# A change to a kernel

A Trainium2 kernel in Tile for eight cores. Each change is traced through the code before it is run; then its result is given, and at the end why.

## The inputs

From the reference program:

~~~python
D_MODEL = 2048
BATCH = 1
SEQ = 256
DEPTH = 2
CHUNK = 64
Q_BLOCK = 128
EPS = 1e-6
N_BRANCH = 3
BRANCH_WIDTH = D_MODEL // 2
A_NOPE = 128
A_ROPE = 64
A_V = 128
A_HEADS = BRANCH_WIDTH // A_V
A_Q_RANK = D_MODEL // 4
A_KV_RANK = D_MODEL // 8
A_ROPE_THETA = 10000.0
B_DK = 64
B_DV = 128
B_HEADS = BRANCH_WIDTH // B_DV
B_ROT = B_DK // 4
B_ROPE_THETA = 500000.0
C_DH = 128
C_HEADS = BRANCH_WIDTH // C_DH
C_LEFT_CHUNKS = 8
C_BAND = (C_LEFT_CHUNKS + 1) * CHUNK
C_REL_MAX = 128
C_N_REL = (CHUNK - 1) + C_REL_MAX + 1
IN_SPLITS = (A_Q_RANK, A_KV_RANK, A_ROPE, BRANCH_WIDTH,
             B_HEADS * 2 * B_DK, B_HEADS * 2 * B_DK, B_HEADS * B_DV, BRANCH_WIDTH,
             C_HEADS * C_DH, C_HEADS * C_DH, C_HEADS * C_DH, BRANCH_WIDTH,
             N_BRANCH * D_MODEL)
D_IN = sum(IN_SPLITS)
SPLIT_POINTS = tuple(int(v) for v in np.cumsum(IN_SPLITS)[:-1])
kernel_name = "hybrid_mla_diff_chunkband_block"
_drawn_inputs = setup_float32
def setup_float32(seed: int = 0) -> dict:
    key = jax.random.key(0)
    ks = jax.random.split(key, 18)
    def nrm(k, shape, scale):
        return jax.random.normal(k, shape, jnp.float32) * scale
    def gain(k, shape):
        return 1.0 + 0.02 * jax.random.normal(k, shape, jnp.float32)
    return {
        "x": nrm(ks[0], (BATCH, SEQ, D_MODEL), 1.0),
        "g_pre": gain(ks[1], (DEPTH, D_MODEL)),
        "w_in": nrm(ks[2], (DEPTH, D_MODEL, D_IN), D_MODEL ** -0.5),
        "a_g_cq": gain(ks[3], (DEPTH, A_Q_RANK)),
        "a_g_ckv": gain(ks[4], (DEPTH, A_KV_RANK)),
        "a_w_uq": nrm(ks[5], (DEPTH, A_Q_RANK, A_HEADS * (A_NOPE + A_ROPE)), A_Q_RANK ** -0.5),
        "a_w_ukv": nrm(ks[6], (DEPTH, A_KV_RANK, A_HEADS * (A_NOPE + A_V)), A_KV_RANK ** -0.5),
        "a_g_q": gain(ks[7], (DEPTH, A_NOPE + A_ROPE)),
        "a_g_k": gain(ks[8], (DEPTH, A_NOPE + A_ROPE)),
        "b_g_q": gain(ks[9], (DEPTH, B_DK)),
        "b_g_k": gain(ks[10], (DEPTH, B_DK)),
        "b_lam": nrm(ks[11], (DEPTH, 4, B_DK), 0.1),
        "b_g_sub": gain(ks[12], (DEPTH, B_DV)),
        "c_g_q": gain(ks[13], (DEPTH, C_DH)),
        "c_g_k": gain(ks[14], (DEPTH, C_DH)),
        "c_rel_bias": nrm(ks[15], (DEPTH, C_HEADS, C_N_REL), 0.2),
        "w_branch": nrm(ks[16], (DEPTH, N_BRANCH, BRANCH_WIDTH, D_MODEL), BRANCH_WIDTH ** -0.5),
        "w_out": nrm(ks[17], (DEPTH, D_MODEL, D_MODEL), D_MODEL ** -0.5),
    }
def setup_float32(seed=0):
    import zlib
    import numpy as np
    out = dict(_drawn_inputs(seed))
    spreads = {}
    factors = {'g_pre': 3.761,
     'a_g_cq': 8.0,
     'a_g_ckv': 8.0,
     'a_g_q': 8.0,
     'a_g_k': 8.0,
     'b_g_q': 7.198,
     'b_g_k': 6.957,
     'b_g_sub': 8.0,
     'c_g_q': 8.0,
     'c_g_k': 8.0,
     'c_rel_bias': 4.613}
    for name, (base, spread) in spreads.items():
        noise = np.random.default_rng([zlib.crc32(name.encode()), seed]).standard_normal(out[name].shape)
        drawn = base * np.exp(spread * noise) if base else spread * noise
        out[name] = jnp.asarray(drawn.astype(out[name].dtype))
    for name, factor in factors.items():
        out[name] = (out[name] * factor).astype(out[name].dtype)
    return out
def setup_inputs():
    return {k: jnp.asarray(v).astype(jnp.bfloat16) for k, v in setup_float32(0).items()}
~~~

## The kernel

This version passes the check below. Parts that the changes do not touch are left out, as marked.

~~~python
# ... lines 1 to 4 stand in the diff
from concourse import mybir
BF = mybir.dt.bfloat16
F32 = mybir.dt.float32
FR = mybir.dt.float32r
F16 = mybir.dt.float16
I32 = mybir.dt.int32
ALU = mybir.AluOpType
ACTF = mybir.ActivationFunctionType
AX = mybir.AxisListType
EPS = 1e-6
NEG = -1e30
GROUPS = [list(range(8))]
# ... lines 17 to 29 left out
def _constants():
    bf = ml_dtypes.bfloat16
    tf = np.zeros((2, 128, 528), np.float32)
    tb = np.zeros((2, 128, 256), np.float32)
    cb, sb = _rope_table(16, 500000.0)
# ... lines 35 to 57 left out
    ca, sa = _rope_table(64, 10000.0)
# ... lines 59 to 62 left out
    cc = np.zeros((128, 1664), np.float32)
# ... lines 64 to 81 left out
def kernel(tc, ins, outs):
    nc = tc.nc
    out = outs[0]
    V, S, T, G, SP = nc.vector, nc.scalar, nc.tensor, nc.gpsimd, nc.sync
    mm = T.matmul
    def mmx(*a, **k):
        return T.matmul(*a, skip_group_check=True, **k)
    tfn, tbn, cfn, ccn = _constants()
    tf_d = nc.inline_tensor(tfn, "tcon_f")
    tb_d = nc.inline_tensor(tbn, "tcon_b")
    cf_d = nc.inline_tensor(cfn, "ccon_f")
    cc_d = nc.inline_tensor(ccn, "ccon_b")
    rel_d = nc.dram_tensor("rel_ext", [4, 384], BF)
    with tc.sbuf_pool(name="const", bufs=1) as cp, tc.sbuf_pool(name="wts", bufs=1) as wp, \
            tc.sbuf_pool(name="work", bufs=1) as kp, tc.psum_pool(name="ps", bufs=1) as pp:
# ... lines 97 to 103 stand in the diff
        x = ins["x"]
        xn = []
        xv = x[0].rearrange("(t p) n -> p t n", p=128)
        ccb = cp.tile([128, 1664], BF, name="ccb")
        SP.dma_start(out=ccb[:, 0:128], in_=cc_d[:, 0:128])
        for c in range(2):
# ... lines 110 to 115 left out
        SP.dma_start(out=gp[0:32, :], in_=ins["g_pre"].rearrange("l (k p) -> (l k) p", p=128))
        tabs = cp.tile([4, 192], BF, name="tabs")
        SP.dma_start(out=tabs[:], in_=ins["c_rel_bias"].rearrange("l h n -> (l h) n"))
# ... lines 119 to 137 left out
        pid = SP.partition_id()
        par = SP.snap(pid & 1)
        half = SP.snap(pid >> 1)
        bc_off = SP.snap(par * 4096 + half * 256)
        ident, flip = ccb[:, 0:128], ccb[:, 128:256]
        maskf = ccb[:, 512:768]
        maskq, maskk = ccb[:, 768:1024], ccb[:, 1024:1280]
        selq, selk = ccb[:, 1280:1408], ccb[:, 1408:1536]
        rotA = ccb[:, 384:512]
        w_in = ins["w_in"]
        W = [{}, {}]
        wvs = [w_in[l].rearrange("(k p) n -> p k n", p=128) for l in range(2)]
        def load_l(l):
            d, wv = W[l], wvs[l]
            t = wp.tile([128, 16, 128], BF, name="wL")
            G.memset(t[:, :, 104:128], 0.0)
            SP.dma_start(out=t[:, :, 0:64], in_=wv[:, :, bass.ds(pid * 64, 64)])
            SP.dma_start(out=t[:, :, 64:96], in_=wv[:, :, bass.ds(pid * 32 + 512, 32)])
            SP.dma_start(out=t[:, :, 96:104], in_=wv[:, :, bass.ds(pid * 8 + 768, 8)])
            d["L"] = [t]
        def load_qk(l):
            d, wv = W[l], wvs[l]
            d["Q"], d["K"] = [], []
            for c in range(4):
                ks = slice(c * 4, c * 4 + 4)
                for nm, s in (("Q", 0), ("K", 1)):
# ... lines 164 to 177 stand in the diff
        def load_u(l):
            d = W[l]
            t = wp.tile([128, 4, 256], BF, name="wUQ")
            V.memset(t[:, :, 128:256], 0.0)
            tr = wp.tile([128, 4, 192], BF, name="wUQr")
            for t_ in range(4):
                SP.dma_start(out=tr[:, t_, :], in_=ins["a_w_uq"][l].rearrange("(r t p) n -> t r p n", r=8, t=4)[t_])
            d["UQc"] = (t, tr)
            d["UQ"] = t
            t = wp.tile([128, 2, 256], BF, name="wUKV")
            for t_ in range(2):
                SP.dma_start(out=t[:, t_, :], in_=ins["a_w_ukv"][l].rearrange("(r t p) n -> t r p n", r=8, t=2)[t_])
            d["UKV"] = t
        def copy_u(l):
            t, tr = W[l]["UQc"]
# ... lines 193 to 214 stand in the diff
            for n in (1, 2, 0):
                t = wp.tile([128, 8, 256], BF, name=f"wB{n}")
                SP.dma_start(out=t[:], in_=ins["w_branch"][l, n].rearrange("(k p) n -> p k n", p=128))
                d["BR"][n] = t
            d["O"] = []
# ... lines 220 to 223 left out
        load_l(0)
        for a_ in names[4:]:
            load_param(SP, *a_)
        SP.dma_start(out=rel_d[:, :], in_=ext[:])
        load_qk(0)
        hk = rel_d[0:1, :]
# ... lines 230 to 237 stand in the diff
        G.dma_start(out=vec[0:2, 0:64], in_=ins["a_g_cq"][:, bass.ds(gid * 64, 64)])
        G.dma_start(out=vec[0:2, 64:96], in_=ins["a_g_ckv"][:, bass.ds(gid * 32, 32)])
        G.dma_start(out=vec[30:32, :], in_=ins["g_pre"][1:2, bass.ds(gid * 256, 256)].rearrange("o (c p) -> (o c) p", p=128))
        for a_ in names[0:4]:
            load_param(G, *a_)
        G.dma_start(out=ccb[:, 128:1664], in_=cc_d[:, 128:1664])
        tff = cp.tile([128, 528], F32, name="tff")
        G.dma_start(out=tff[:], in_=tf_d[bass.ds(gpar, 1), :, :].rearrange("o p n -> p (o n)"))
        tbb = cp.tile([128, 256], BF, name="tbb")
        G.dma_start(out=tbb[:], in_=tb_d[bass.ds(gpar, 1), :, :].rearrange("o p n -> p (o n)"))
        lamb = wk([128, 512], BF, "t1", 6)
        G.dma_start(out=lamb[:], in_=ins["b_lam"].rearrange("l f d -> (l f d)").partition_broadcast(128))
        cff = cp.tile([128, 640], F32, name="cff")
        G.dma_start(out=cff[:], in_=cf_d[:, :])
        xs = wk([128, 2, 256], BF, "t1", 6)
        G.dma_start(out=xs[:], in_=xv[:, :, bass.ds(gid * 256, 256)])
# ... lines 254 to 257 left out
        m01 = [tff[:, 514:515], tff[:, 515:516]]
        alpha, qsc = tff[:, 516:517], tff[:, 517:518]
# ... lines 260 to 262 left out
        epst = cp.tile([128, 1], F32, name="epst")
# ... lines 264 to 266 left out
        xg = [cp.tile([128, 8, 256], F16, name=f"xg{c}") for c in range(2)]
        xlo = [cp.tile([128, 8, 256], F16, name=f"xlo{c}", tag=f"exA{c}") for c in range(2)]
        stG = cp.tile([128, 8, 2], F32, name="stG")
# ... lines 270 to 273 left out
        stat0 = cp.tile([128, 2, 4], F32, name="stat0")
# ... lines 275 to 277 left out
        for tb in range(2):
# ... lines 279 to 288 left out
        for tb in range(2):
# ... lines 290 to 309 left out
            o128 = cp.tile([128, 128], FR, name="o128")
# ... lines 311 to 313 left out
            ones64F = cp.tile([128, 128], FR, name="ones64F")
# ... lines 315 to 342 left out
            Fb = cp.tile([128, 4, 256], BF, name="Fb")
# ... lines 344 to 365 left out
                V.tensor_scalar(tmp[:, 0:1], gcol("cq", l), flagC, None, op0=ALU.mult)
                V.scalar_tensor_tensor(gg[:, 4:5], gcol("bq", l), flagB, tmp[:, 0:1], op0=ALU.mult, op1=ALU.add)
                V.tensor_scalar(tmp[:, 1:2], gcol("ck", l), flagC, None, op0=ALU.mult)
# ... lines 369 to 391 left out
            layer_tables(0)
        def bc2(ap, n=2):
            return ap.unsqueeze(1).to_broadcast([128, n, 256])
        def v2(t, n=256):
            return t.rearrange("p (a b) -> p a b", b=n)
# ... lines 397 to 404 stand in the diff
            def xk(r, cb):
                return xg[cb][:, r, :]
            def wc(lst, r, cb):
                kb = 2 * r + cb
                per = 16 // len(lst)
                return lst[kb // per][:, kb % per]
            pair = l == 0
            wdt, wtag = (F32, "f") if pair else (F16, "h")
            last = {}
            def split(src, tag, p=slice(0, 128), n=512, dt=F16, eng=None):
                hi = wk([128, n], dt, tag + "h", 1)
                S.copy(hi[p, :], src)
                lo = wk([128, n], dt, {"qA": "q0l", "kA": "q1l"}.get(tag, tag + "l"), 1)
                last["v"] = V.tensor_tensor(lo[p, :], src, hi[p, :], op=ALU.subtract)
# ... lines 419 to 438 stand in the diff
            with tc.collective(replica_groups=GROUPS, shared_outs=[t[:] for t in latG], sems=np_) as cc:
# ... lines 440 to 522 stand in the diff
                zc = wk([128, 512], F32, "fzc", 2)
                V.tensor_scalar(zc[:, 0:n * 256], z[:, 0:n * 256], -40.0, None, op0=ALU.max)
                S.activation(zc[:, 0:n * 256], zc[:, 0:n * 256], ACTF.Exp, scale=-1.0)
                S.activation(zc[:, 0:n * 256], zc[:, 0:n * 256], ACTF.Ln, bias=onet[:])
                if dst is not None:
                    S.activation(dst, zc[:, 0:n * 256], ACTF.Exp, scale=-1.0)
# ... lines 529 to 626 stand in the diff
                V.tensor_tensor(krs[:], latG[0][:, 6, :], latG[1][:, 6, :], op=ALU.add)
                V.tensor_copy(krf[:], krs[:])
                krs = krs[:]
# ... lines 630 to 703 stand in the diff
                return gB[h % 2][:, 2 * (h // 2) + (n - 1), :]
            with tc.collective(replica_groups=GROUPS, shared_outs=[yG[0][:], yG[1][:]], sems=2) as cc:
                ninc = []
                def project(n, cb):
                    psY = (acc if cb == 0 else sm)("psY")
# ... lines 709 to 714 left out
                for cb in range(2):
                    ta, tb_ = project(1, cb), project(2, cb)
                    V.tensor_tensor(ta[:], ta[:], tb_[:], op=ALU.add)
                    part.append(ta)
                for cb in range(2):
                    t = project(0, cb)
                    yl = wk([128, 256], F16, f"yl{cb}", 1)
                    V.tensor_tensor(yl[:], part[cb][:], t[:], op=ALU.add)
# ... lines 723 to 728 stand in the diff
                for cb in range(2):
                    for ob in range(2):
                        for r in range(8):
                            mm(psOut[ob][:, 0:256], w["O"][cb][:, r, ob * 128:ob * 128 + 128], yG[cb][:, r, :], start=cb == 0 and r == 0, stop=cb == 1 and r == 7)
                x1 = cp.tile([128, 2, 256], F32, name="x1")
                sqx = wk([128, 2, 256], BF, "t1", 6)
                stS = wk([128, 2], F32, "stS", 1)
                with tc.collective(replica_groups=GROUPS, shared_outs=[xg[0][:], xg[1][:], stG[:]], sems=3) as cc:
                    ninc = []
                    for ob in range(2):
# ... lines 739 to 742 left out
                        ninc.append(cc.remote_dma_broadcast_einops(xg[ob][:], xl[:], remote_sem=cc.sems[ob], repeat="R p f -> S p R f"))
# ... lines 744 to 747 left out
                    for tb in range(2):
                        for ob in range(2):
                            mm(pst1[:, tb:tb + 1], sqx[:, ob, tb * 128:tb * 128 + 128], ones1[:], start=ob == 0, stop=ob == 1)
                    S.copy(stS[:], pst1[:, 0:2])
                    n2 = cc.remote_dma_broadcast_einops(stG[:], stS[:], remote_sem=cc.sems[2], repeat="R p f -> S p R f")
# ... lines 753 to 761 stand in the diff
                    ninc = []
                    for tb in range(2):
                        psF = acc("psF")
                        ts = slice(tb * 128, tb * 128 + 128)
                        for cb in range(2):
# ... lines 767 to 772 left out
                        ninc.append(cc.remote_dma_broadcast_einops(og[tb][:], ol[:], remote_sem=cc.sems[tb], repeat="R p f -> S p R f"))
                    for tb in range(2):
                        cc.wait_inc(cc.sems[tb], ninc[tb], acquire=[og[tb][:]])
                for tb in range(2):
                    (SP if tb else S).dma_start(out=out[0, tb * 128:tb * 128 + 128, :].rearrange("p (r f) -> p r f", r=8), in_=og[tb][:])
~~~

## The check

Each version is built for the chip and then run in the instruction-level simulator with its race detector on. The run must end, and the outputs must be finite and agree with the reference within bounds. A version can fail by a data race, a semaphore race, a deadlock, NaN or inf, wrong values, a read of memory that it has not written, or a refusal by the build. The simulator fills memory that was never written with NaN and refuses most reads of bytes that still belong to an earlier tile. Tile gives a tile its slot at its first write; tiles of one tag take their slots in the order in which the code first writes them, while other ready work may be reordered; a deadlock over slots is found when the kernel is built.

## Change 1, to the kernel above

~~~diff
--- before.py
+++ after.py
@@ -1,4 +1,5 @@
 import math
+from collections import deque
 import ml_dtypes
 import numpy as np
 import concourse.bass as bass
@@ -97,7 +98,9 @@
         def acc(name):
             return pp.tile([128, 512], F32, name=name, tag="acc", bufs=4)
         def sm(name):
-            return pp.tile([128, 512], F32, name=name, tag="sm", bufs=4)
+            return pp.tile([128, 512], F32, name=name, tag="sm", bufs=3)
+        def ob_(name):
+            return pp.tile([128, 512], F32, name=name, tag="ob", bufs=1)
         def wk(shape, dt, tag, bufs, name=None):
             return kp.tile(shape, dt, name=name or tag, tag=tag, bufs=bufs)
         S.preload_act_table_set("natural_log_exp_and_others")
@@ -164,14 +167,20 @@
                     t = wp.tile([128, 4, 256], BF, name=f"w{nm}{c}")
                     SP.dma_start(out=t[:], in_=wv[:, ks, bass.ds(bc_off + (1856 + 1024 * s), 256)])
                     d[nm].append(t)
-        def load_vz(l):
+        def load_v(l, ts=None):
             d, wv = W[l], wvs[l]
-            d["V"], d["Z"] = [], []
-            for nm, s in (("V", 2), ("Z", 3)):
-                for c in range(2):
-                    t = wp.tile([128, 8, 256], BF, name=f"w{nm}{c}")
-                    SP.dma_start(out=t[:], in_=wv[:, c * 8:c * 8 + 8, bass.ds(bc_off + (1856 + 1024 * s), 256)])
-                    d[nm].append(t)
+            d["V"] = []
+            for c in range(2):
+                t = ts[c] if ts else wp.tile([128, 8, 256], BF, name=f"wV{c}")
+                SP.dma_start(out=t[:], in_=wv[:, c * 8:c * 8 + 8, bass.ds(bc_off + (1856 + 2048), 256)])
+                d["V"].append(t)
+        def load_z(l):
+            d, wv = W[l], wvs[l]
+            d["Z"] = []
+            for c in range(2):
+                t = wp.tile([128, 8, 256], BF, name=f"wZ{c}")
+                SP.dma_start(out=t[:], in_=wv[:, c * 8:c * 8 + 8, bass.ds(bc_off + (1856 + 3072), 256)])
+                d["Z"].append(t)
             t = wp.tile([128, 16, 128], BF, name="wAZ")
             SP.dma_start(out=t[:], in_=wv[:, :, bass.ds(pid * 128 + 832, 128)])
             d["AZ"] = t
@@ -193,22 +202,24 @@
             V.tensor_copy(t[:, :, 0:128], tr[:, :, 0:128])
             for t_ in range(4):
                 V.tensor_copy(t[:, t_, 128:256].rearrange("p (a b) -> p a b", b=16)[:, :, 0:8], tr[:, t_, 128:192].rearrange("p (a b) -> p a b", b=8))
-        def gate_load(l):
-            for nm, tg in (("wG0", "wG0"), ("wG1", "wG1")):
-                t = wp.tile([128, 16, 256], BF, name=nm + "n", tag=tg)
+        def late_load(l):
+            ts = []
+            for nm in ("wV0", "wV1", "wG00", "wG01", "wG10", "wG11"):
+                t = wp.tile([128, 8, 256], BF, name=nm + "n", tag=nm)
                 V.tensor_copy(t[:, 0, 0:1], stG[:, 0, 0:1])
-                load_g(l, (int(nm[2]),), t)
+                ts.append(t)
+            load_v(l, ts[0:2])
+            load_g(l, 0, ts[2:4])
+            load_g(l, 1, ts[4:6])
             with tc.issue_after(W[l]["Gd"].ins):
                 load_o(l)
-        def load_g(l, ns, t=None):
+        def load_g(l, n, ts=None):
             d, wv = W[l], wvs[l]
-            d.setdefault("G", {})
-            for n in ns:
-                if t is None or n != ns[0]:
-                    t = wp.tile([128, 16, 256], BF, name=f"wG{n}", tag=f"wG{n % 2}")
-                for c in range(2):
-                    d["Gd"] = SP.dma_start(out=t[:, c * 8:c * 8 + 8], in_=wv[:, c * 8:c * 8 + 8, bass.ds(pid * 256 + (10048 + 2048 * n), 256)])
-                d["G"][n] = t
+            d.setdefault("G", {})[n] = []
+            for c in range(2):
+                t = ts[c] if ts else wp.tile([128, 8, 256], BF, name=f"wG{n}{c}", tag=f"wG{n}{c}" if n < 2 else f"wV{c}")
+                d["Gd"] = SP.dma_start(out=t[:], in_=wv[:, c * 8:c * 8 + 8, bass.ds(pid * 256 + (10048 + 2048 * n), 256)])
+                d["G"][n].append(t)
         def load_o(l):
             d = W[l]
             d["BR"] = [None] * 3
@@ -230,8 +241,10 @@
         hb = wk([128, 4, 256], BF, "ft", 2)
         SP.dma_start(out=hb[:], in_=bass.AP(tensor=hk.tensor, offset=0, ap=[[1, 128], [384, 4], [1, 256]]))
         load_u(0)
-        load_vz(0)
-        load_g(0, (0, 1))
+        load_v(0)
+        load_z(0)
+        load_g(0, 0)
+        load_g(0, 1)
         load_o(0)
         gid = G.partition_id()
         gpar = G.snap(gid & 1)
@@ -397,8 +410,9 @@
         yG = [cp.tile([128, 8, 256], F16, name=f"yG{c}", tag=f"xn{c}") for c in range(2)]
         gB = [cp.tile([128, 8, 256], F16, name=f"gB{c}", tag=f"exA{c}") for c in range(2)]
         gA = cp.tile([128, 8, 256], F16, name="gA")
-        stsum = cp.tile([128, 2], F32, name="stsum0")
-        V.reduce_sum(stsum[:], stat0[:], axis=AX.X)
+        stsum_ = cp.tile([128, 2], F32, name="stsum0")
+        V.reduce_sum(stsum_[:], stat0[:], axis=AX.X)
+        stsum = lambda: stsum_
         for l in range(2):
             w, k = W[l], lyr[l]
             korder = [(r, cb) for r in range(8) for cb in range(2)] if l == 0 else [(r, cb) for cb in range(2) for r in range(8)]
@@ -419,20 +433,61 @@
                 return [hi, lo]
             def terms(a, b):
                 return [(a[0], b[0])] + ([(a[0], b[1]), (a[1], b[0])] if pair else [])
-            psL, psQ, psK = acc("psL"), acc("psQ"), acc("psK")
+            region = tc.manual_schedule(engines={mybir.EngineType.PE, mybir.EngineType.DVE, mybir.EngineType.Activation})
+            region.__enter__()
             xs_ = [xg, xlo] if pair else [xg]
             np_ = len(xs_)
-            for i, (r, cb) in enumerate(korder):
-                for m_, xx in enumerate(xs_):
-                    last_l = mm(psL[:, 0:256], w["L"][0][:, 2 * r + cb, :], xx[cb][:, r, :], start=i == 0 and m_ == 0, stop=i == 15 and m_ == np_ - 1)
+            todo = deque()
+            def fill(n):
+                for _ in range(min(n, len(todo))):
+                    todo.popleft()()
+            def proj(ps_, cols, wget, xx_list, f_first=True):
+                out_ = []
+                for i, (r, cb) in enumerate(korder):
+                    for m_, xx in enumerate(xx_list):
+                        f, e = i == 0 and m_ == 0, i == 15 and m_ == len(xx_list) - 1
+                        for j, (pc, wcol) in enumerate(cols):
+                            def go(r=r, cb=cb, xx=xx, f=f, e=e, j=j, pc=pc, wcol=wcol):
+                                mmx(ps_()[:, pc:pc + 256], wget(r, cb)[:, wcol:wcol + 128], xx[cb][:, r, :], start=f and j == 0, stop=e)
+                            out_.append(go)
+                return out_
+            def lazy(alloc, name):
+                box = []
+                def get():
+                    if not box:
+                        box.append(alloc(name))
+                    return box[0]
+                return get
+            two = [(0, 0), (256, 128)]
+            psL, psQ, psK, psV = lazy(acc, "psL"), lazy(acc, "psQ"), lazy(acc, "psK"), lazy(acc, "psV")
+            psZ, psAZ = lazy(acc, "psZ"), lazy(acc, "psAZ")
+            gL = proj(psL, [(0, 0)], lambda r, cb: w["L"][0][:, 2 * r + cb, :], xs_)
+            gQ = proj(psQ, two, lambda r, cb: wc(w["Q"], r, cb), xs_)
+            gK = proj(psK, two, lambda r, cb: wc(w["K"], r, cb), xs_)
+            gZ = proj(psZ, two, lambda r, cb: wc(w["Z"], r, cb), [xg])
+            gAZ = proj(psAZ, [(0, 0)], lambda r, cb: w["AZ"][:, 2 * r + cb, :], [xg])
+            gV = []
+            for tb in range(2):
+                for i, (r, cb) in enumerate(korder):
+                    def go(tb=tb, i=i, r=r, cb=cb):
+                        mm(psV()[:, tb * 256:tb * 256 + 256], xk(r, cb)[:, tb * 128:tb * 128 + 128], wc(w["V"], r, cb), start=i == 0, stop=i == 15)
+                    gV.append(go)
+            psG = [lazy(acc, f"psG{n}") for n in range(3)]
+            gG = [proj(psG[n], two, lambda r, cb, n=n: wc(w["G"][n], r, cb), [xg]) for n in range(3)]
+            if l == 0:
+                todo.extend(gL + gQ)
+                fill(32 + 24)
+            else:
+                todo.extend(gL[0:8] + gQ[0:16] + gL[8:16] + gQ[16:32])
+                fill(8 + 16 + 8 + 6)
             sqL = wk([128, 256], FR, "t1", 6)
-            S.activation(sqL[:], psL[:, 0:256], ACTF.Square)
+            S.activation(sqL[:], psL()[:, 0:256], ACTF.Square)
             psSt = sm("psSt")
             mm(psSt[:, 0:256], selS[:], sqL[:], start=True, stop=True)
             stl = wk([128, 256], F32, "t1", 6)
             S.copy(stl[:], psSt[:, 0:256])
             latf = wk([128, 256], F32, "t1", 6) if pair else wk([128, 256], F16, "lat1", 1)
-            V.scalar_tensor_tensor(latf[:], psL[:, 0:256], k["glat"], stl[:], op0=ALU.mult, op1=ALU.add)
+            V.scalar_tensor_tensor(latf[:], psL()[:, 0:256], k["glat"], stl[:], op0=ALU.mult, op1=ALU.add)
             lsnd = split(latf[:], "lt", n=256, dt=BF) if pair else [latf]
             ldt = BF if pair else F16
             latG = [cp.tile([128, 7, 256], ldt, name=f"latG{l}{i}", tag=f"latG{i}") for i in range(np_)]
@@ -440,83 +495,86 @@
                 ninc = [cc.remote_dma_broadcast_einops(latG[i][:], lsnd[i][0:112, :], remote_sem=cc.sems[i], repeat="R (t p) f -> S (R p) t f", sizes={"t": 7, "p": 16}) for i in range(np_)]
                 for i in range(np_):
                     cc.wait_inc(cc.sems[i], ninc[i], acquire=[latG[i][:]])
-            with tc.issue_after(last_l.ins):
-                for i, (r, cb) in enumerate(korder):
-                    for m_, xx in enumerate(xs_):
-                        f, e = i == 0 and m_ == 0, i == 15 and m_ == np_ - 1
-                        for p_, lst in ((psQ, w["Q"]), (psK, w["K"])):
-                            for j in range(2):
-                                mmx(p_[:, j * 256:j * 256 + 256], wc(lst, r, cb)[:, j * 128:j * 128 + 128], xx[cb][:, r, :], start=f and j == 0, stop=e)
-            if l == 0:
-                load_l(1)
-                load_qk(1)
             st4 = wk([128, 4], F32, "st4", 1)
             w2 = wk([128, 2], F32, "w2", 1)
-            V.tensor_scalar(w2[:], stsum[:], 1.0 / 2048, EPS, op0=ALU.mult, op1=ALU.add)
+            V.tensor_scalar(w2[:], stsum()[:], 1.0 / 2048, EPS, op0=ALU.mult, op1=ALU.add)
             V.tensor_tensor(w2[:], w2[:], sc2[:], op=ALU.mult)
             V.tensor_scalar(st4[:, 2:4], w2[:], EPS, None, op0=ALU.mult)
             lnx = wk([128, 2], F32, "lnx", 1)
             S.activation(lnx[:], w2[:], ACTF.Ln)
             S.activation(st4[:, 0:2], lnx[:], ACTF.Exp, scale=-0.5)
             dg = wk([128, 4, 128], FR, "sq", 2)
-            psS = sm("psS")
             for i in range(4):
                 V.tensor_scalar(dg[:, i, :], identf, st4[:, i:i + 1], None, op0=ALU.mult)
+            fill(len(todo))
+            psS = sm("psS")
             mm(psS[:], onesF[:], dg[:].rearrange("p a b -> p (a b)"), start=True, stop=True)
             sxb = wk([128, 512], F32, "sxb", 1)
             S.copy(sxb[:], psS[:])
             rstdB, epsxB = sxb[:, 0:256], sxb[:, 256:512]
             epsxE = wk([128, 256], F32, "epsxE", 1)
-            V.tensor_scalar(epsxE[:], epsxB, EPS, None, op0=ALU.mult)
-            def qknorm(psq, ct, rt, which):
+            def qk1(psq, ct):
                 u = wk([128, 512], FR, "u", 2)
                 S.copy(u[:], psq[:])
                 sq = wk([128, 512], FR, "sq", 2)
                 S.activation(sq[:], psq[:], ACTF.Square)
+                t1 = wk([128, 512 if pair else 1024], wdt, "ft", 2)[:, 0:512]
+                V.tensor_tensor(v2(t1), v2(psq[:]), bc2(ct[:]), op=ALU.mult)
+                return u, sq, t1
+            def qk2(u, sq, rt):
                 pss = sm("pss")
                 mm(pss[:], onesbcF[:], sq[:], start=True, stop=True)
                 psr = sm("psr")
                 mm(psr[:], rt[:], u[:], start=True, stop=True)
+                return pss, psr
+            def qk3(pss, psr, t1):
                 v = wk([128, 512], F32, "fv", 2)
                 V.tensor_tensor(v2(v[:]), v2(pss[:]), bc2(epsxB), op=ALU.add)
                 S.activation(v[:], v[:], ACTF.Ln)
                 S.activation(v[:], v[:], ACTF.Exp, scale=-0.5)
-                t1 = wk([128, 512 if pair else 1024], wdt, "ft", 2)[:, 0:512]
-                V.tensor_tensor(v2(t1), v2(psq[:]), bc2(ct[:]), op=ALU.mult)
                 t2 = wk([128, 512 if pair else 1024], wdt, "ft2", 1)[:, 0:512]
                 V.tensor_tensor(v2(t2), v2(psr[:]), bc2(sinb), op=ALU.mult)
                 V.tensor_tensor(t1, t1, t2, op=ALU.add)
-                if which == "k":
-                    if pair:
-                        V.tensor_tensor(t1, t1, v[:], op=ALU.mult)
-                        return split(t1, "kt")
-                    kt = wk([128, 512], F16, "kth", 1)
-                    last["v"] = V.tensor_tensor(kt[:], t1, v[:], op=ALU.mult)
-                    return [kt]
-                res = []
                 if pair:
                     V.tensor_tensor(t1, t1, v[:], op=ALU.mult)
-                for i in range(2):
-                    q = wk([128, 512], F16, f"q{i}h", 1)
-                    if pair:
-                        S.activation(q[:], t1, ACTF.Copy, scale=m01[i])
-                        ql = wk([128, 512], F16, f"q{i}l", 1)
-                        V.scalar_tensor_tensor(ql[:], t1, m01[i], q[:], op0=ALU.mult, op1=ALU.subtract)
-                        res.append([q, ql])
-                    else:
-                        V.scalar_tensor_tensor(q[:], t1, m01[i], v[:], op0=ALU.mult, op1=ALU.mult)
-                        res.append([q])
-                return res
-            qT = qknorm(psQ, k["cq"], k["rq"], "q")
-            kT = qknorm(psK, k["ck"], k["rk"], "k")
-            kT_last = last["v"]
-            psV = acc("psV")
-            for tb in range(2):
-                for i, (r, cb) in enumerate(korder):
-                    mm(psV[:, tb * 256:tb * 256 + 256], xk(r, cb)[:, tb * 128:tb * 128 + 128], wc(w["V"], r, cb), start=i == 0, stop=i == 15)
+                return v
+            uq_, sqq, t1q = qk1(psQ(), k["cq"])
+            V.tensor_scalar(epsxE[:], epsxB, EPS, None, op0=ALU.mult)
+            todo.extend(gK)
+            fill(10)
+            pss, psr = qk2(uq_, sqq, k["rq"])
+            vq = qk3(pss, psr, t1q)
+            qT = []
+            for i in range(2):
+                q = wk([128, 512], F16, f"q{i}h", 1)
+                if pair:
+                    S.activation(q[:], t1q, ACTF.Copy, scale=m01[i])
+                    ql = wk([128, 512], F16, f"q{i}l", 1)
+                    V.scalar_tensor_tensor(ql[:], t1q, m01[i], q[:], op0=ALU.mult, op1=ALU.subtract)
+                    qT.append([q, ql])
+                else:
+                    V.scalar_tensor_tensor(q[:], t1q, m01[i], vq[:], op0=ALU.mult, op1=ALU.mult)
+                    qT.append([q])
+            fill(len(todo))
+            if l == 0:
+                load_l(1)
+                load_qk(1)
+            uk_, sqk, t1k = qk1(psK(), k["ck"])
+            todo.extend(gV)
+            fill(10)
+            pss, psr = qk2(uk_, sqk, k["rk"])
+            vk = qk3(pss, psr, t1k)
+            if pair:
+                kT = split(t1k, "kt")
+            else:
+                kt = wk([128, 512], F16, "kth", 1)
+                V.tensor_tensor(kt[:], t1k, vk[:], op=ALU.mult)
+                kT = [kt]
+            fill(len(todo))
             vt = wk([128, 2, 256], F16, "vt", 1)
             for tb in range(2):
-                S.activation(vt[:, tb, :], psV[:, tb * 256:tb * 256 + 256], ACTF.Copy, scale=st4[:, tb:tb + 1])
+                S.activation(vt[:, tb, :], psV()[:, tb * 256:tb * 256 + 256], ACTF.Copy, scale=st4[:, tb:tb + 1])
+            load_g(l, 2)
             def sigm(ps_, n, dst):
                 z = wk([128, 512], F32, "ft", 2)
                 V.tensor_tensor(v2(z[:, 0:n * 256]), v2(ps_[:, 0:n * 256]), bc2(rstdB, n), op=ALU.mult)
@@ -529,98 +587,146 @@
                     return None
                 S.activation(zc[:, 0:n * 256], zc[:, 0:n * 256], ACTF.Exp, scale=-1.0)
                 return z, zc
-            psZ = acc("psZ")
-            for j in range(2):
-                for i, (r, cb) in enumerate(korder):
-                    mm(psZ[:, j * 256:j * 256 + 256], wc(w["Z"], r, cb)[:, j * 128:j * 128 + 128], xk(r, cb), start=i == 0, stop=i == 15)
-            z, zc = sigm(psZ, 2, None)
-            zbc = wk([128, 512], F32, "zbc", 1)
-            V.tensor_tensor(zbc[:], z[:], zc[:], op=ALU.mult)
-            def softmax(psc, nk, n, cf_, tagn):
+            def smax1(psc, nk, n):
                 nm_ = wk([128, 2], F32, "nm", 4)
                 V.reduce_max(nm_[:, 0:n], psc[:, 0:n * nk].rearrange("p (a b) -> p a b", b=nk), axis=AX.X, negate=True)
                 su = wk([128, 2], F32, "su", 4)
-                ps_, dgs = [], []
+                ps_ = []
                 for i in range(n):
                     p_ = wk([128, 256], F16, f"P{i}", 3)
                     S.activation(p_[:, 0:nk], psc[:, i * nk:(i + 1) * nk], ACTF.Exp, bias=nm_[:, i:i + 1], accum_out=su[:, i:i + 1])
                     ps_.append(p_)
+                return ps_, su
+            def smax2(su, n, cf_):
                 rc = wk([128, 2], F32, "rc", 4)
                 V.reciprocal(rc[:, 0:n], su[:, 0:n])
                 if cf_ is not None:
                     V.tensor_tensor(rc[:, 0:n], rc[:, 0:n], cf_[:, 0:n], op=ALU.mult)
+                dgs = []
                 for i in range(n):
                     d_ = wk([128, 128], F16, f"D{i}", 3)
                     V.tensor_scalar(d_[:], ident, rc[:, i:i + 1], None, op0=ALU.mult)
                     dgs.append(d_)
-                return ps_, dgs
-            def attend(P, D, n, vv, po):
+                return dgs
+            def transp(P, D, n):
                 pst = sm("pst")
                 for s_, (kb, qb) in enumerate(((0, 0), (0, 1), (1, 1))):
                     for i in range(n):
                         mm(pst[:, s_ * 128:s_ * 128 + 128], P[qb][i][:, kb * 128:kb * 128 + 128], D[qb][i][:], start=i == 0, stop=i == n - 1)
                 pT = wk([128, 384], F16, "pT", 2)
                 S.copy(pT[:], pst[:, 0:384])
+                return pT
+            def attend(pT, vv, po):
                 mmx(po, vv(0), pT[:, 0:256], start=True, stop=False)
                 mmx(po[:, 128:256], vv(1), pT[:, 256:384], start=False, stop=True)
-            psO = sm("psO")
-            for j in range(2):
-                P, D = [], []
+            def scores(j, qb):
+                nk = 128 * (qb + 1)
+                psc = sm("psc")
+                for i in range(2):
+                    for m_, (qq, kk_) in enumerate(terms(qT[i], kT)):
+                        mm(psc[:, i * nk:(i + 1) * nk], qq[:, j * 256 + qb * 128:j * 256 + qb * 128 + 128], kk_[:, j * 256:j * 256 + nk], start=m_ == 0, stop=False)
+                    mm(psc[:, i * nk:(i + 1) * nk], flip, Fb[:, 2 * l + j, 256 - nk:256], start=False, stop=True)
+                return psc
+            todo.extend(gZ)
+            fill(len(todo))
+            P, D = [[], []], [[], []]
+            def head(j, between):
+                pc = [scores(j, 0), scores(j, 1)]
+                between()
+                sus = []
                 for qb in range(2):
-                    nk = 128 * (qb + 1)
-                    psc = sm("psc")
-                    for i in range(2):
-                        for m_, (qq, kk_) in enumerate(terms(qT[i], kT)):
-                            mm(psc[:, i * nk:(i + 1) * nk], qq[:, j * 256 + qb * 128:j * 256 + qb * 128 + 128], kk_[:, j * 256:j * 256 + nk], start=m_ == 0, stop=False)
-                        mm(psc[:, i * nk:(i + 1) * nk], flip, Fb[:, 2 * l + j, 256 - nk:256], start=False, stop=True)
-                    p_, d_ = softmax(psc, nk, 2, coef[l], f"{j}{qb}")
-                    P.append(p_)
-                    D.append(d_)
-                attend(P, D, 2, lambda tb, j=j: vt[:, tb, j * 128:j * 128 + 128], psO[:, j * 256:j * 256 + 256])
-            sq = wk([128, 512], FR, "sq", 2)
-            S.activation(sq[:], psO[:], ACTF.Square)
-            pss = sm("pss")
-            mm(pss[:], o128[:], sq[:], start=True, stop=True)
-            v = wk([128, 512], F32, "fv", 2)
-            S.activation(v[:], pss[:], ACTF.Ln, bias=epst[:])
-            S.activation(v[:], v[:], ACTF.Exp, scale=alpha)
-            V.tensor_tensor(v[:], v[:], zbc[:], op=ALU.mult)
-            brBC = wk([128, 2, 256], F16, "brBC", 1)
-            V.scalar_tensor_tensor(brBC[:].rearrange("p a b -> p (a b)"), psO[:], k["gsub"], v[:], op0=ALU.mult, op1=ALU.mult)
-            with tc.issue_after(kT_last.ins):
-                copy_u(l)
-            psm = sm("psm")
+                    p_, su = smax1(pc[qb], 128 * (qb + 1), 2)
+                    P[j].append(p_)
+                    sus.append(su)
+                for qb in range(2):
+                    D[j].append(smax2(sus[qb], 2, coef[l]))
+            todo.extend(gAZ)
+            head(0, lambda: fill(16))
+            z_bc, zc_bc = sigm(psZ(), 2, None)
+            head(1, lambda: None)
+            zbc = wk([128, 512], F32, "zbc", 1)
+            V.tensor_tensor(zbc[:], z_bc[:], zc_bc[:], op=ALU.mult)
+            if l == 0:
+                load_z(1)
+            copy_u(l)
+            psqA, pskA = lazy(acc, "psqA"), lazy(acc, "pskA")
+            psm, psva, psk2 = lazy(sm, "psm"), lazy(sm, "psva"), lazy(ob_, "psk2")
+            gU = []
+            for h_ in range(2):
+                for m_ in range(4 * np_):
+                    def go(h_=h_, m_=m_, i=m_ // 4, t_=m_ % 4):
+                        mm(psqA()[:, h_ * 256:h_ * 256 + 256], w["UQ"][:, t_, h_ * 128:h_ * 128 + 128], latG[i][:, t_, :], start=m_ == 0, stop=m_ == 4 * np_ - 1)
+                    gU.append(go)
+            for m_ in range(2 * np_):
+                def go(m_=m_, i=m_ // 2, t_=m_ % 2):
+                    mm(pskA()[:, 0:256], w["UKV"][:, t_, 0:128], latG[i][:, 4 + t_, :], start=m_ == 0, stop=m_ == 2 * np_ - 1)
+                gU.append(go)
+            for fn in gU:
+                fn()
+            pT0 = transp(P[0], D[0], 2)
+            todo.extend(gG[0])
+            fill(4)
             for i in range(np_):
-                mm(psm[:, 0:256], selq, latG[i][:, 6, :], start=i == 0, stop=i == np_ - 1)
+                mm(psm()[:, 0:256], selq, latG[i][:, 6, :], start=i == 0, stop=i == np_ - 1)
             for i in range(np_):
-                mm(psm[:, 256:512], selk, latG[i][:, 6, :], start=i == 0, stop=i == np_ - 1)
-            epl = wk([128, 512], F32, "epl", 1)
-            V.scalar_tensor_tensor(v2(epl[:]), v2(psm[:]), EPS, bc2(epsxE[:]), op0=ALU.mult, op1=ALU.add)
-            psk2 = sm("psk2")
+                mm(psm()[:, 256:512], selk, latG[i][:, 6, :], start=i == 0, stop=i == np_ - 1)
             for tb in range(2):
                 for i in range(np_):
-                    mm(psk2[:, tb:tb + 1], latG[i][:, 6, tb * 128:tb * 128 + 128], selk[:, 0:1], start=i == 0, stop=i == np_ - 1)
+                    mm(psk2()[:, tb:tb + 1], latG[i][:, 6, tb * 128:tb * 128 + 128], selk[:, 0:1], start=i == 0, stop=i == np_ - 1)
+            epl = wk([128, 512], F32, "epl", 1)
+            V.scalar_tensor_tensor(v2(epl[:]), v2(psm()[:]), EPS, bc2(epsxE[:]), op0=ALU.mult, op1=ALU.add)
             skv = wk([128, 2], F32, "skv", 1)
-            V.tensor_tensor(skv[:], psk2[:, 0:2], st4[:, 2:4], op=ALU.add)
+            V.tensor_tensor(skv[:], psk2()[:, 0:2], st4[:, 2:4], op=ALU.add)
+            pT1 = transp(P[1], D[1], 2)
+            psO = ob_("psO")
+            attend(pT0, lambda tb: vt[:, tb, 0:128], psO[:, 0:256])
+            fill(5)
+            attend(pT1, lambda tb: vt[:, tb, 128:256], psO[:, 256:512])
+            sqo = wk([128, 512], FR, "sq", 2)
+            S.activation(sqo[:], psO[:], ACTF.Square)
             S.activation(skv[:], skv[:], ACTF.Ln)
             S.activation(skv[:], skv[:], ACTF.Exp, scale=-0.5)
-            psva = sm("psva")
             for tb in range(2):
                 for m_ in range(2 * np_):
                     i, t_ = m_ // 2, m_ % 2
-                    mm(psva[:, tb * 128:tb * 128 + 128], latG[i][:, 4 + t_, tb * 128:tb * 128 + 128], w["UKV"][:, t_, 128:256], start=m_ == 0, stop=m_ == 2 * np_ - 1)
-            va = wk([128, 2, 128], F16, "va", 1)
-            for tb in range(2):
-                S.activation(va[:, tb, :], psva[:, tb * 128:tb * 128 + 128], ACTF.Copy, scale=skv[:, tb:tb + 1])
-            psq = sm("psq")
-            for h_ in range(2):
-                for m_ in range(4 * np_):
-                    i, t_ = m_ // 4, m_ % 4
-                    mm(psq[:, h_ * 256:h_ * 256 + 256], w["UQ"][:, t_, h_ * 128:h_ * 128 + 128], latG[i][:, t_, :], start=m_ == 0, stop=m_ == 4 * np_ - 1)
-            psk = sm("psk")
-            for m_ in range(2 * np_):
-                i, t_ = m_ // 2, m_ % 2
-                mm(psk[:, 0:256], w["UKV"][:, t_, 0:128], latG[i][:, 4 + t_, :], start=m_ == 0, stop=m_ == 2 * np_ - 1)
+                    mm(psva()[:, tb * 128:tb * 128 + 128], latG[i][:, 4 + t_, tb * 128:tb * 128 + 128], w["UKV"][:, t_, 128:256], start=m_ == 0, stop=m_ == 2 * np_ - 1)
+            psso = sm("psso")
+            mm(psso[:], o128[:], sqo[:], start=True, stop=True)
+            if l == 0:
+                load_u(1)
+            def an1(psn, rope_src, ct):
+                sq = wk([128, 512], FR, "sq", 2)
+                S.activation(sq[:, 0:256], psn, ACTF.Square)
+                S.activation(sq[:, 256:512], rope_src, ACTF.Square)
+                t1 = wk([128, 512], F32, "ft", 2)
+                V.tensor_tensor(t1[:, 256:512], rope_src, ct[:], op=ALU.mult)
+                return sq, t1
+            def an2(sq, rt, rope_f):
+                pss = sm("pss")
+                mm(pss[:, 0:256], o128[:], sq[:, 0:256], start=True, stop=True)
+                mm(pss[:, 256:512], ones64F[:], sq[:, 256:512], start=True, stop=True)
+                psr = sm("psr")
+                mm(psr[:, 0:256], rt[:], rope_f, start=True, stop=True)
+                return pss, psr
+            def an3(pss, psr, t1, epsr):
+                v = wk([128, 512], F32, "fv", 2)
+                if epsr[0] is epsr[1]:
+                    V.tensor_tensor(v2(v[:]), v2(pss[:]), bc2(epsr[0]), op=ALU.add)
+                else:
+                    V.tensor_tensor(v[:, 0:256], pss[:, 0:256], epsr[0], op=ALU.add)
+                    V.tensor_tensor(v[:, 256:512], pss[:, 256:512], epsr[1], op=ALU.add)
+                S.activation(v[:], v[:], ACTF.Ln)
+                S.activation(v[:], v[:], ACTF.Exp, scale=-0.5)
+                t2 = wk([128, 512], F32, "ft2", 1)
+                V.tensor_tensor(t2[:, 0:256], psr[:, 0:256], sinA, op=ALU.mult)
+                V.tensor_tensor(t1[:, 256:512], t1[:, 256:512], t2[:, 0:256], op=ALU.add)
+                return v
+            def an4(psn, gn, v, t1, tag):
+                o = t1 if pair else wk([128, 512], F16, tag + "h", 1)
+                V.scalar_tensor_tensor(o[:, 0:256], psn, gn, v[:, 0:256], op0=ALU.mult, op1=ALU.mult)
+                V.tensor_tensor(o[:, 256:512], t1[:, 256:512], v[:, 256:512], op=ALU.mult)
+                return split(o[:], tag) if pair else [o]
+            sinA = cff[:, 384:640]
             krf = wk([128, 256], FR, "t1", 6)
             if pair:
                 krs = wk([128, 256], F32, "t1", 6)
@@ -630,74 +736,74 @@
             else:
                 V.tensor_copy(krf[:], latG[0][:, 6, :])
                 krs = latG[0][:, 6, :]
-            def anorm(psn, rope_src, ro, rope_f, gn, ct, rt, epsr, tag):
-                sq = wk([128, 512], FR, "sq", 2)
-                S.activation(sq[:, 0:256], psn, ACTF.Square)
-                S.activation(sq[:, 256:512], rope_src, ACTF.Square)
-                pss = sm("pss")
-                mm(pss[:, 0:256], o128[:], sq[:, 0:256], start=True, stop=True)
-                mm(pss[:, 256:512], ones64F[:], sq[:, 256:512], start=True, stop=True)
-                psr = sm("psr")
-                mm(psr[:, 0:256], rt[:], rope_f, start=True, stop=True)
-                v = wk([128, 512], F32, "fv", 2)
-                V.tensor_tensor(v[:, 0:256], pss[:, 0:256], epsr[0], op=ALU.add)
-                V.tensor_tensor(v[:, 256:512], pss[:, 256:512], epsr[1], op=ALU.add)
-                S.activation(v[:], v[:], ACTF.Ln)
-                S.activation(v[:], v[:], ACTF.Exp, scale=-0.5)
-                t1 = wk([128, 512], F32, "ft", 2)
-                V.tensor_tensor(t1[:, 256:512], rope_src, ct[:], op=ALU.mult)
-                t2 = wk([128, 512], F32, "ft2", 1)
-                V.tensor_tensor(t2[:, 0:256], psr[:, 0:256], sinA, op=ALU.mult)
-                V.tensor_tensor(t1[:, 256:512], t1[:, 256:512], t2[:, 0:256], op=ALU.add)
-                o = t1 if pair else wk([128, 512], F16, tag + "h", 1)
-                V.scalar_tensor_tensor(o[:, 0:256], psn, gn, v[:, 0:256], op0=ALU.mult, op1=ALU.mult)
-                V.tensor_tensor(o[:, 256:512], t1[:, 256:512], v[:, 256:512], op=ALU.mult)
-                return split(o[:], tag) if pair else [o]
-            sinA = cff[:, 384:640]
             ur = wk([128, 512], FR, "u", 2)
-            S.copy(ur[:, 0:256], psq[:, 256:512])
-            qA = anorm(psq[:, 0:256], psq[:, 256:512], None, ur[:, 0:256], k["gaq"], k["caq"], k["raq"], (epl[:, 0:256], epl[:, 0:256]), "qA")
-            kA = anorm(psk[:, 0:256], krs, None, krf[:], k["gak"], k["cak"], k["rak"], (epl[:, 256:512], epsxB), "kA")
-            psZ = acc("psAZ")
-            for i, (r, cb) in enumerate(korder):
-                mm(psZ[:, 0:256], w["AZ"][:, 2 * r + cb, :], xk(r, cb), start=i == 0, stop=i == 15)
-            z, zc = sigm(psZ, 1, None)
+            S.copy(ur[:, 0:256], psqA()[:, 256:512])
+            sa, ta = an1(psqA()[:, 0:256], psqA()[:, 256:512], k["caq"])
+            vo = wk([128, 512], F32, "fv", 2)
+            S.activation(vo[:], psso[:], ACTF.Ln, bias=epst[:])
+            S.activation(vo[:], vo[:], ACTF.Exp, scale=alpha)
+            fill(4)
+            pssa, psra = an2(sa, k["raq"], ur[:, 0:256])
+            V.tensor_tensor(vo[:], vo[:], zbc[:], op=ALU.mult)
+            brBC = wk([128, 2, 256], F16, "brBC", 1)
+            V.scalar_tensor_tensor(brBC[:].rearrange("p a b -> p (a b)"), psO[:], k["gsub"], vo[:], op0=ALU.mult, op1=ALU.mult)
+            cc_br = tc.collective(replica_groups=GROUPS, shared_outs=[gB[0][:], gB[1][:], gA[:]], sems=3)
+            cc = cc_br.__enter__()
+            ninc = [cc.remote_dma_broadcast_einops(gB[i][:], brBC[:, i, :], remote_sem=cc.sems[i], repeat="R p f -> S p R f") for i in range(2)]
+            el = epl[:, 0:256]
+            va_ = an3(pssa, psra, ta, (el, el))
+            sk_, tk_ = an1(pskA()[:, 0:256], krs, k["cak"])
+            fill(6)
+            pssk, psrk = an2(sk_, k["rak"], krf[:])
+            qA = an4(psqA()[:, 0:256], k["gaq"], va_, ta, "qA")
+            vk_ = an3(pssk, psrk, tk_, (epl[:, 256:512], epsxB))
+            kA = an4(pskA()[:, 0:256], k["gak"], vk_, tk_, "kA")
+            va = wk([128, 2, 128], F16, "va", 1)
+            for tb in range(2):
+                S.activation(va[:, tb, :], psva()[:, tb * 128:tb * 128 + 128], ACTF.Copy, scale=skv[:, tb:tb + 1])
+            z_a, zc_a = sigm(psAZ(), 1, None)
             za = wk([128, 256], F32, "za", 1)
-            V.tensor_tensor(za[:], z[:, 0:256], zc[:, 0:256], op=ALU.mult)
-            if l == 0:
-                load_vz(1)
-                load_u(1)
-            P, D = [], []
+            V.tensor_tensor(za[:], z_a[:, 0:256], zc_a[:, 0:256], op=ALU.mult)
+            fill(len(todo))
+            todo.extend(gG[1])
+            fill(14 if pair else 6)
+            pcA = []
             for qb in range(2):
                 nk = 128 * (qb + 1)
-                psc = sm("psc")
+                psc = sm("pscA")
                 for m_, (qq, kk_) in enumerate(terms(qA, kA)):
                     for o_ in (0, 256):
                         mm(psc[:, 0:nk], qq[:, o_ + qb * 128:o_ + qb * 128 + 128], kk_[:, o_:o_ + nk], start=m_ == 0 and o_ == 0, stop=False)
                 mm(psc[:, 0:nk], maskq[:, qb * 128:qb * 128 + 128], maskk[:, 0:nk], start=False, stop=True)
-                p_, d_ = softmax(psc, nk, 1, None, f"a{qb}")
-                P.append(p_)
-                D.append(d_)
-            psOA = sm("psOA")
-            attend(P, D, 1, lambda tb: va[:, tb, :], psOA[:, 0:256])
+                pcA.append(psc)
+            PA, DA, sus = [], [], []
+            for qb in range(2):
+                p_, su = smax1(pcA[qb], 128 * (qb + 1), 1)
+                PA.append(p_)
+                sus.append(su)
+            for qb in range(2):
+                DA.append(smax2(sus[qb], 1, None))
+            gates = [None] * 3
+            def gate(n):
+                gt = wk([128, 512], F16, f"gt{n}", 1)
+                sigm(psG[n](), 2, gt[:])
+                gates[n] = gt
+            fill(14)
+            pTA = transp(PA, DA, 1)
+            fill(len(todo))
+            todo.extend(gG[2])
+            psOA = ob_("psOA")
+            attend(pTA, lambda tb: va[:, tb, :], psOA[:, 0:256])
             brA = wk([128, 256], F16, "brA", 1)
             V.tensor_tensor(brA[:], psOA[:, 0:256], za[:], op=ALU.mult)
-            gates = []
-            for n in range(3):
-                psG = acc("psG")
-                for cb2 in range(2):
-                    for i, (r, cb) in enumerate(korder):
-                        mm(psG[:, cb2 * 256:cb2 * 256 + 256], w["G"][n][:, 2 * r + cb, cb2 * 128:cb2 * 128 + 128], xk(r, cb), start=i == 0, stop=i == 15)
-                gt = wk([128, 512], F16, f"gt{n}", 1)
-                sigm(psG, 2, gt[:])
-                gates.append(gt)
-                if n == 0:
-                    load_g(l, (2,))
-            with tc.collective(replica_groups=GROUPS, shared_outs=[gB[0][:], gB[1][:], gA[:]], sems=3) as cc:
-                ninc = [cc.remote_dma_broadcast_einops(gg_[:], src_, remote_sem=cc.sems[i], repeat="R p f -> S p R f")
-                        for i, (gg_, src_) in enumerate(((gB[0], brBC[:, 0, :]), (gB[1], brBC[:, 1, :]), (gA, brA[:])))]
-                for i, gg_ in enumerate((gB[0], gB[1], gA)):
-                    cc.wait_inc(cc.sems[i], ninc[i], acquire=[gg_[:]])
+            ninc.append(cc.remote_dma_broadcast_einops(gA[:], brA[:], remote_sem=cc.sems[2], repeat="R p f -> S p R f"))
+            for i, gg_ in enumerate((gB[0], gB[1], gA)):
+                cc.wait_inc(cc.sems[i], ninc[i], acquire=[gg_[:]])
+            cc_br.__exit__(None, None, None)
+            gate(0)
+            gate(1)
+            fill(len(todo))
+            gate(2)
             def bact(n, h):
                 if n == 0:
                     return gA[:, h, :]
@@ -723,6 +829,7 @@
                     ninc.append(cc.remote_dma_broadcast_einops(yG[cb][:], yl[:], remote_sem=cc.sems[cb], repeat="R p f -> S p R f"))
                 for cb in range(2):
                     cc.wait_inc(cc.sems[cb], ninc[cb], acquire=[yG[cb][:]])
+            region.__exit__(None, None, None)
             if l == 0:
                 layer_tables(1)
                 psOut = [acc("psOut0"), acc("psOut1")]
@@ -753,9 +860,11 @@
                     for ob in range(2):
                         cc.wait_inc(cc.sems[ob], ninc[ob], acquire=[xg[ob][:]])
                     cc.wait_inc(cc.sems[2], n2, acquire=[stG[:]])
-                gate_load(1)
-                stsum = cp.tile([128, 2], F32, name="stsum1")
-                V.reduce_sum(stsum[:], stG[:].rearrange("p r t -> p t r"), axis=AX.X)
+                late_load(1)
+                def stsum():
+                    t = cp.tile([128, 2], F32, name="stsum1")
+                    V.reduce_sum(t[:], stG[:].rearrange("p r t -> p t r"), axis=AX.X)
+                    return t
             else:
                 og = [cp.tile([128, 8, 256], BF, name=f"og{c}", tag=f"exA{c}") for c in range(2)]
                 with tc.collective(replica_groups=GROUPS, shared_outs=[og[0][:], og[1][:]], sems=2) as cc:
~~~

### Trace

1. Hunks in order.
- Import of `deque`.
- PSUM tag `sm` goes from 4 to 3 banks. New tag `ob` has 1, so the sum stays 4 + 3 + 1 = 8.
- `load_vz` is split into `load_v` and `load_z`.
- `gate_load` becomes `late_load`. Gate weights become [128,8,256] tiles, with G2 under tags `wV0`/`wV1`.
- Prologue loads are renamed.
- `stsum` becomes a callable.
- The layer body enters `tc.manual_schedule` for PE, DVE and Activation. Projections become closures in `todo`, drained by `fill`.
- qknorm is split into `qk1`, `qk2` and `qk3`. The q, k and V phases interleave with fills.
- softmax is split into `smax1`, `smax2` and `transp`. Both heads are scored before any transpose.
- Branch A is reordered. The branch collective is opened by hand, with gates at the end.
- The region is closed before the output projection.
- `late_load(1)` and a lazy `stsum` for layer 1.

2. PSUM size: does it fit? Each [128,512] F32 tile is 2048 bytes, one bank. The total is eight banks, which the Trainium skill's PSUM page gives as the count.

3. Weight tags. Formerly `wG0` and `wG1` held 16·256·2 = 8192 bytes each. Now there are four tiles of 8·256·2 = 4096, the same 16384 bytes. G2 reuses `wV{c}`. `load_g(l, 2)` is written after `fill(len(todo))` drained `gV`, so every reader of the V weights precedes the new write in the code. `wc` with a list of two gives per = 8: kb 0 goes to list[0][0], kb 7 to list[0][7], kb 15 to list[1][7]. This matches the halves loaded.

4. Projection closures. For `gQ`, pass 0 (r=0, cb=0, m_=0) gives j=0 `start=True` on columns 0:256, then j=1 `start=False` on 256:512. The first clears the bank's bits and the second overwrites. A middle entry i=7 accumulates; i=15 with the last m_ stops. Layer 0 has 16·2·2 = 64 closures for Q and 32 for L, and `fill(32 + 24)` finishes L before `psL` is squared. In layer 1, 8+16+8 = 32 entries cover all 16 of L. Q is drained by `fill(len(todo))` before `qk1(psQ(), ...)`. Late binding is handled by default arguments.

5. Slots of `acc` in write order, up to the gates: psL, psQ, psK, psV, psZ, psAZ, psqA, pskA, psG0, psG1, psG2. psZ needs psL, last read for `latf`, earlier. psAZ needs psQ, last read in `qk1`. psqA needs psK and pskA needs psV, both read already. psG0 needs psZ, read by `sigm(psZ(), 2, None)` between the heads. psG1 can take the bank of psqA, read in the first `an4`, before `todo.extend(gG[1])`. psG2 can take that of pskA, read in the second `an4`. No cycle in this tag.

6. Slots of `sm`, three banks. psSt, psS, pss and psr pass through in order. Head 0 takes two `psc` tiles and head 1 two more; the fourth reuses a bank read by head 0's Exps. Later psva stays live until `S.activation(va...)`, which follows `kA`. Can psra still get a bank? psso was read by `S.activation(vo[:], psso[:], ...)` before `an2`. With allocation from a free pool that bank serves psra, then pssk and psrk take those released in `an3`. A strict rotation would point at psva, but allocation is from free slots. This holds.

7. Tag `ob`, one bank: psk2 is read by the `skv` add before psO is first written. psO is last read for `brBC`, ahead of psOA. Fine.

8. SBUF rotating tags in the new head order. `fv`: vq, vk, vo, va_, vk_ with two slots; each third tile finds its predecessor read. `ft`: z_bc is read by `zbc` before `tk_`. `sq`: sqo is read by the psso matmul before `sk_`. All close.

9. Tags `P{i}` and `D{i}` are still allocated with 3: `p_ = wk([128, 256], F16, f"P{i}", 3)` and `d_ = wk([128, 128], F16, f"D{i}", 3)`. Do three suffice? Tag P0 by hand:
- head 0, qb 0: slot 0.
- head 0, qb 1: slot 1.
- head 1, qb 0: slot 2.
- head 1, qb 1: a fourth tile; all three slots are occupied.
The only readers of `P[0]` are the matmuls in `transp(P[0], D[0], 2)`, written after `head(1, ...)`. So the ACT Exp of head 1, qb 1 waits for those PE matmuls.

10. Can PE reach them? On PE after the scores of head 1 come the `gU` closures, run by `for fn in gU: fn()`, and only then `pT0 = transp(P[0], D[0], 2)`. The first `gU` entry reads `w["UQ"][:, t_, ...]`, whose data come from `V.tensor_copy(t[:, :, 0:128], tr[:, :, 0:128])` in `copy_u(l)`. That call stands after `head(1, ...)`.

11. Can DVE reach `copy_u`? Its earlier work includes `smax2(sus[1], 2, coef[l])` of head 1, whose `V.reciprocal(rc[:, 0:n], su[:, 0:n])` reads the `accum_out` of the very Exp from step 9. The chain closes: ACT Exp waits for the PE transpose; PE transpose stands behind `gU`; `gU` waits for the DVE copies; those stand behind the reciprocal; the reciprocal waits for the Exp.

12. Does it depend on P alone? With the `P` wait set aside, the fourth `D0` in the same `smax2` is a DVE write that needs `D[0][0]`, also read only by `transp`. PE is held by `gU`, which waits on DVE `copy_u`, behind that write. This is a second loop, without ACT.

13. Could a reorder escape? Outside the region a scheduler could hoist the transposes over `gU`, since no data edge joins them. Here all three engines are named in `tc.manual_schedule`, entered by `region.__enter__()` before these lines and left after the y exchange, so their written order is kept. The old body transposed each head before scoring the next: two P0 tiles per head, with the next head's tiles able to follow. That margin is gone. Layer 0 already meets the loop.

14. Remaining places. `load_z(1)` follows all 16 `gAZ` entries and the `gZ` entries. `load_u(1)` follows the last read of `w["UKV"]` by psva. `stsum()` is called once per layer, after stG is acquired. `psO` and `sxb` operands are legal for DVE, with at most one PSUM tensor each. The hand-opened collective sends gB, then gA, waits on sems 0 to 2, then exits. No other fault appears.

15. Weighing: the slot loop of steps 9 to 12 holds on every order the region allows and would be found at build, before any value exists. The remaining doubt is whether the region truly pins the order of PE and DVE. The forecast is a deadlock over the `P`/`D` slots.

Verdict before the run: it deadlocks (chance of passing: 8 in 100).

### Result

The version deadlocked.

~~~text
concourse.bass_interp.DeadlockException: Deadlock detected!
Tile ctaq1_1322 (needed by I-1323, InstTensorScalarPtr from kernel.py::399) is waiting for a slot of tag 'ctaq' of pool 'const' (bufs=1); all of that tag's slots are held by ctaq0_413.
Tile ctak1_1324 (needed by I-1325, InstTensorScalarPtr from kernel.py::399) is waiting for a slot of tag 'ctak' of pool 'const' (bufs=1); all of that tag's slots are held by ctak0_415.
Tile rtaq1_1330 (needed by I-1331, InstTensorScalarPtr from kernel.py::403) is waiting for a slot of tag 'rtaq' of pool 'const' (bufs=1); all of that tag's slots are held by rtaq0_421.
Tile rtak1_1332 (needed by I-1333, InstTensorScalarPtr from kernel.py::403) is waiting for a slot of tag 'rtak' of pool 'const' (bufs=1); all of that tag's slots are held by rtak0_423.
Tile P0_877 (needed by I-878, InstActivation from kernel.py::597) is waiting for a slot of tag 'P0' (without tag= or offset=, a tile's tag is its name) of pool 'work' (bufs=3); all of that tag's slots are held by P0_817, P0_824, P0_870.
Tile wUQr_994 (needed by I-995, InstDMACopy from kernel.py::193) is waiting for a slot of tag 'wUQr' (without tag= or offset=, a tile's tag is its name) of pool 'wts' (bufs=1); all of that tag's slots are held by wUQr_159.
Tile wUKV_999 (needed by I-1000, InstDMACopy from kernel.py::198) is waiting for a slot of tag 'wUKV' (without tag= or offset=, a tile's tag is its name) of pool 'wts' (bufs=1); all of that tag's slots are held by wUKV_164.
If the tiles on a line above must be live at the same time, raise bufs= for their tag or give some of them another tag.
Core 0, ins I-880, InstActivation from kernel.py::597 deadlocked waiting for instruction I-878, InstActivation from kernel.py::597 to start in instruction I-880
Core 0, ins I-889, InstReciprocal from kernel.py::602 deadlocked waiting for instruction I-878, InstActivation from kernel.py::597 to complete in instruction I-889
[cut]
~~~

## Trying a fix

Steps 9 to 11 found it: P0_877 (I-878) finds P0_817, P0_824 and P0_870 holding all three slots, and I-889 is the reciprocal behind it. Transposing head 0 after head 1's scores but before its Exps frees P and D without more SBUF. The message is cut.

~~~diff
--- before.py
+++ after.py
@@ -644,5 +644,6 @@
             head(0, lambda: fill(16))
             z_bc, zc_bc = sigm(psZ(), 2, None)
-            head(1, lambda: None)
+            pT0 = []
+            head(1, lambda: pT0.append(transp(P[0], D[0], 2)))
             zbc = wk([128, 512], F32, "zbc", 1)
             V.tensor_tensor(zbc[:], z_bc[:], zc_bc[:], op=ALU.mult)
@@ -664,5 +665,4 @@
             for fn in gU:
                 fn()
-            pT0 = transp(P[0], D[0], 2)
             todo.extend(gG[0])
             fill(4)
@@ -680,5 +680,5 @@
             pT1 = transp(P[1], D[1], 2)
             psO = ob_("psO")
-            attend(pT0, lambda tb: vt[:, tb, 0:128], psO[:, 0:256])
+            attend(pT0[0], lambda tb: vt[:, tb, 0:128], psO[:, 0:256])
             fill(5)
             attend(pT1, lambda tb: vt[:, tb, 128:256], psO[:, 256:512])
~~~

The head 0 transposes need only head 0's Exps and `smax2`, all written earlier, so the fourth `P` and `D` tiles find readers already issued. Of three `sm` banks, head 1's two `psc` tiles hold two and `pst` takes one that head 0 released; `pT` keeps two buffers. No space is added. The recount of the other tags finds no second loop; what remains is a race or slot fault resting on left-out lines. Chance of passing: 83 in 100.

The patched version passed the check.

The run confirms that the head 0 transposes, placed between head 1's scores and its Exps, break the deadlock; it was not run on a chip. It cures the fault. Given up is the room to run head 1's Exps and the `gU` matmuls before those transposes; both heads are still scored first. Four buffers for `P{i}` and `D{i}` would be another place, at a cost in SBUF whose room rests on left-out lines.

## Why change 1 failed

The deciding rule is in the message: a tile waits while all slots of its tag are held. `tc.manual_schedule` keeps PE, DVE and Activation in written order, so the transposes could not move up; that the region pins the order is inferred from its name and the deadlock. In the old body `attend` transposed each head before the next was scored, so two `P0` tiles sufficed per head.

On a chip. The build stops while the instructions are being ordered, so no program exists and nothing reaches a chip.

The trace in hindsight. Steps 9 to 11 decided it and hold. One detail of step 1 is false: `transp` was split out of the old `attend`, not out of `softmax`, which became `smax1` and `smax2`; nothing later rests on it. One detail of step 14 holds for layer 1 only: in layer 0 `stsum()` returns the sum of `stat0` and is called before `stG` is acquired; the verdict does not rest on it. The second loop, step 12 on `D`, follows from the code, but the patched version releases `P` and `D` by the same transposes, so no run shows that loop alone. Step 13 took the region to pin the engines' order and step 15 kept a doubt about it; the deadlock supports step 13. Step 6 rests on allocation from free slots; the patched version, with `sm` still at three banks, builds.

To carry over. When a reorder under a manual schedule moves a consumer past further producers of the same tag, count the tiles live before the first release against `bufs`, and follow what that release waits for on the other engines.
